# Feed-forward hand-over from up to down projection, modulation-column pacing, and earlier row stores in the final norm

A Trainium2 kernel in Tile, reviewed for correctness before it was run.

## The reference

~~~python
import jax, jax.numpy as jnp
from jax import lax
import numpy as np
D_MODEL = 1024
BATCH = 1
SEQ = 1024
DEPTH = 2
CHUNK = 64
N_A_LAYERS = max(1, DEPTH // 2)
N_B_LAYERS = DEPTH - N_A_LAYERS
A_HEADS = 16
A_HEAD_DIM = D_MODEL // A_HEADS
A_LEFT_CHUNKS = 8
A_BAND = (A_LEFT_CHUNKS + 1) * CHUNK
A_MAX_REL = 2 * CHUNK
B_HEADS = 16
B_NOPE_DIM = 64
B_ROPE_DIM = 32
B_V_DIM = 64
B_Q_LORA = 384
B_KV_LORA = 256
ROPE_THETA = 10000.0
Q_BLOCK = 128
FFN_DIM = 2816
CONV_WIDTH = 3
NORM_EPS = 1e-6
NEG_INF = -1e30
kernel_name = "yoco_chunkrel_mla_convffn_adaln"
def rms_norm(x, g):
    xf = x.astype(jnp.float32)
    y = xf * lax.rsqrt(jnp.mean(xf * xf, axis=-1, keepdims=True) + NORM_EPS)
    return (y * g.astype(jnp.float32)).astype(x.dtype)
def modulate(x, shift, scale):
    return x * (1.0 + scale[:, None, :]) + shift[:, None, :]
def rope_tables(positions):
    half = B_ROPE_DIM // 2
    inv_freq = jnp.power(jnp.float32(ROPE_THETA),
                         -jnp.arange(half, dtype=jnp.float32) * (2.0 / B_ROPE_DIM))
    ang = positions.astype(jnp.float32)[..., None] * inv_freq
    return jnp.cos(ang), jnp.sin(ang)
def apply_rope(t, cos, sin):
    half = t.shape[-1] // 2
    tf = t.astype(jnp.float32)
    t1, t2 = tf[..., :half], tf[..., half:]
    return jnp.concatenate([t1 * cos - t2 * sin, t2 * cos + t1 * sin], axis=-1).astype(t.dtype)
def chunk_rel_attention(hn, wqkv, wo, rel_bias):
    B, S, _ = hn.shape
    nc = S // CHUNK
    qkv = (hn @ wqkv).reshape(B, S, 3, A_HEADS, A_HEAD_DIM)
    q, k, v = qkv[:, :, 0], qkv[:, :, 1], qkv[:, :, 2]
    pad = A_LEFT_CHUNKS * CHUNK
    kp = jnp.pad(k, ((0, 0), (pad, 0), (0, 0), (0, 0)))
    vp = jnp.pad(v, ((0, 0), (pad, 0), (0, 0), (0, 0)))
    qi = jnp.arange(CHUNK)[:, None]
    kj = jnp.arange(A_BAND)[None, :]
    rel = jnp.clip(qi + pad - kj, -A_MAX_REL, A_MAX_REL) + A_MAX_REL
    bias = rel_bias.astype(jnp.float32)[:, rel]
    scale = A_HEAD_DIM ** -0.5
    band_idx = jnp.arange(A_BAND)
    def one_chunk(n):
        start = n * CHUNK
        qc = lax.dynamic_slice_in_dim(q, start, CHUNK, axis=1)
        kc = lax.dynamic_slice_in_dim(kp, start, A_BAND, axis=1)
        vc = lax.dynamic_slice_in_dim(vp, start, A_BAND, axis=1)
        s = jnp.einsum('bqhd,bkhd->bhqk', qc, kc).astype(jnp.float32) * scale + bias[None]
        valid = (start - pad + band_idx) >= 0
        s = jnp.where(valid[None, None, None, :], s, NEG_INF)
        p = jax.nn.softmax(s, axis=-1).astype(vc.dtype)
        return jnp.einsum('bhqk,bkhd->bqhd', p, vc)
    o = lax.map(one_chunk, jnp.arange(nc))
    o = jnp.moveaxis(o, 0, 1).reshape(B, S, A_HEADS * A_HEAD_DIM)
    return o @ wo
def shared_kv(h, c_act, kv_mod_w, kv_mod_b, kv_norm_g, wdkv, kv_lat_norm_g, wuk, wuv, wkr, cos, sin):
    B, S, _ = h.shape
    shift, scale = jnp.split(c_act @ kv_mod_w + kv_mod_b, 2, axis=-1)
    hn = modulate(rms_norm(h, kv_norm_g), shift, scale)
    ckv = rms_norm(hn @ wdkv, kv_lat_norm_g)
    k_nope = (ckv @ wuk).reshape(B, S, B_HEADS, B_NOPE_DIM)
    v = (ckv @ wuv).reshape(B, S, B_HEADS, B_V_DIM)
    k_rope = apply_rope(hn @ wkr, cos, sin)
    return k_nope, k_rope, v
def mla_attention(hn, wdq, q_norm_g, wuq, wqr, wo, k_nope, k_rope, v, cos, sin):
    B, S, _ = hn.shape
    cq = rms_norm(hn @ wdq, q_norm_g)
    q_nope = (cq @ wuq).reshape(B, S, B_HEADS, B_NOPE_DIM)
    q_rope = apply_rope((cq @ wqr).reshape(B, S, B_HEADS, B_ROPE_DIM),
                        cos[:, :, None, :], sin[:, :, None, :])
    key_chunk = jnp.arange(S) // CHUNK
    scale = (B_NOPE_DIM + B_ROPE_DIM) ** -0.5
    def one_block(i):
        start = i * Q_BLOCK
        qn = lax.dynamic_slice_in_dim(q_nope, start, Q_BLOCK, axis=1)
        qr = lax.dynamic_slice_in_dim(q_rope, start, Q_BLOCK, axis=1)
        s = (jnp.einsum('bqhd,bkhd->bhqk', qn, k_nope).astype(jnp.float32)
             + jnp.einsum('bqhd,bkd->bhqk', qr, k_rope).astype(jnp.float32)) * scale
        q_chunk = (start + jnp.arange(Q_BLOCK)) // CHUNK
        mask = key_chunk[None, :] <= q_chunk[:, None]
        s = jnp.where(mask[None, None], s, NEG_INF)
        p = jax.nn.softmax(s, axis=-1).astype(v.dtype)
        return jnp.einsum('bhqk,bkhd->bqhd', p, v)
    o = lax.map(one_block, jnp.arange(S // Q_BLOCK))
    o = jnp.moveaxis(o, 0, 1).reshape(B, S, B_HEADS * B_V_DIM)
    return o @ wo
def conv_ffn(hn, win, conv_w, conv_b, wout):
    S = hn.shape[1]
    u = hn @ win
    up = jnp.pad(u, ((0, 0), (CONV_WIDTH - 1, 0), (0, 0)))
    y = conv_b
    for tap in range(CONV_WIDTH):
        y = y + up[:, tap:tap + S] * conv_w[tap]
    gate, val = jnp.split(y, 2, axis=-1)
    return (jax.nn.silu(gate) * val) @ wout
def setup_inputs(seed: int = 0) -> dict:
    key = jax.random.key(seed)
    ks = iter(jax.random.split(key, 40))
    D = D_MODEL
    def nrm(shape, scale):
        return jax.random.normal(next(ks), shape, jnp.float32) * scale
    def gain(shape):
        return 1.0 + nrm(shape, 0.02)
    x = nrm((BATCH, SEQ, D), 1.0)
    c = nrm((BATCH, D), 1.0)
    positions = (jnp.arange(SEQ, dtype=jnp.int32)[None, :]
                 + jax.random.randint(next(ks), (BATCH, 1), 0, 4096, dtype=jnp.int32))
    return {
        "x": x,
        "c": c,
        "positions": positions,
        "mod_w": nrm((DEPTH, D, 6 * D), 0.5 * D ** -0.5),
        "mod_b": nrm((DEPTH, 6 * D), 0.02),
        "norm1_g": gain((DEPTH, D)),
        "norm2_g": gain((DEPTH, D)),
        "a_wqkv": nrm((N_A_LAYERS, D, 3 * A_HEADS * A_HEAD_DIM), D ** -0.5),
        "a_wo": nrm((N_A_LAYERS, A_HEADS * A_HEAD_DIM, D), (A_HEADS * A_HEAD_DIM) ** -0.5),
        "a_rel_bias": nrm((N_A_LAYERS, A_HEADS, 2 * A_MAX_REL + 1), 0.5),
        "kv_mod_w": nrm((D, 2 * D), 0.5 * D ** -0.5),
        "kv_mod_b": nrm((2 * D,), 0.02),
        "kv_norm_g": gain((D,)),
        "b_wdkv": nrm((D, B_KV_LORA), D ** -0.5),
        "b_kv_lat_norm_g": gain((B_KV_LORA,)),
        "b_wuk": nrm((B_KV_LORA, B_HEADS * B_NOPE_DIM), B_KV_LORA ** -0.5),
        "b_wuv": nrm((B_KV_LORA, B_HEADS * B_V_DIM), B_KV_LORA ** -0.5),
        "b_wkr": nrm((D, B_ROPE_DIM), D ** -0.5),
        "b_wdq": nrm((N_B_LAYERS, D, B_Q_LORA), D ** -0.5),
        "b_q_norm_g": gain((N_B_LAYERS, B_Q_LORA)),
        "b_wuq": nrm((N_B_LAYERS, B_Q_LORA, B_HEADS * B_NOPE_DIM), B_Q_LORA ** -0.5),
        "b_wqr": nrm((N_B_LAYERS, B_Q_LORA, B_HEADS * B_ROPE_DIM), B_Q_LORA ** -0.5),
        "b_wo": nrm((N_B_LAYERS, B_HEADS * B_V_DIM, D), (B_HEADS * B_V_DIM) ** -0.5),
        "f_win": nrm((DEPTH, D, 2 * FFN_DIM), D ** -0.5),
        "f_conv_w": nrm((DEPTH, CONV_WIDTH, 2 * FFN_DIM), CONV_WIDTH ** -0.5),
        "f_conv_b": nrm((DEPTH, 2 * FFN_DIM), 0.02),
        "f_wout": nrm((DEPTH, FFN_DIM, D), FFN_DIM ** -0.5),
        "final_g": gain((D,)),
    }
def reference(x, c, positions, mod_w, mod_b, norm1_g, norm2_g, a_wqkv, a_wo, a_rel_bias,
              kv_mod_w, kv_mod_b, kv_norm_g, b_wdkv, b_kv_lat_norm_g, b_wuk, b_wuv, b_wkr,
              b_wdq, b_q_norm_g, b_wuq, b_wqr, b_wo, f_win, f_conv_w, f_conv_b, f_wout, final_g):
    c_act = jax.nn.silu(c)
    cos, sin = rope_tables(positions)
    h = x
    kv = None
    for l in range(DEPTH):
        mod = c_act @ mod_w[l] + mod_b[l]
        sh1, sc1, g1, sh2, sc2, g2 = jnp.split(mod, 6, axis=-1)
        hn = modulate(rms_norm(h, norm1_g[l]), sh1, sc1)
        if l < N_A_LAYERS:
            mix = chunk_rel_attention(hn, a_wqkv[l], a_wo[l], a_rel_bias[l])
        else:
            j = l - N_A_LAYERS
            mix = mla_attention(hn, b_wdq[j], b_q_norm_g[j], b_wuq[j], b_wqr[j], b_wo[j],
                                kv[0], kv[1], kv[2], cos, sin)
        h = h + g1[:, None, :] * mix
        hn = modulate(rms_norm(h, norm2_g[l]), sh2, sc2)
        h = h + g2[:, None, :] * conv_ffn(hn, f_win[l], f_conv_w[l], f_conv_b[l], f_wout[l])
        if l == N_A_LAYERS - 1:
            kv = shared_kv(h, c_act, kv_mod_w, kv_mod_b, kv_norm_g, b_wdkv, b_kv_lat_norm_g,
                           b_wuk, b_wuv, b_wkr, cos, sin)
    return rms_norm(h, final_g)
_drawn_inputs = setup_inputs
def setup_inputs(seed=0):
    import zlib
    import numpy as np
    out = dict(_drawn_inputs(seed))
    spreads = {}
    factors = {'norm1_g': 8.0,
     'norm2_g': 6.308,
     'a_rel_bias': 3.32,
     'kv_mod_b': 8.0,
     'kv_norm_g': 8.0,
     'b_kv_lat_norm_g': 34.917,
     'b_wkr': 3.607,
     'b_q_norm_g': 8.0,
     'b_wqr': 3.593,
     'f_conv_b': 6.956,
     'final_g': 9.873}
    for name, (base, spread) in spreads.items():
        noise = np.random.default_rng([zlib.crc32(name.encode()), seed]).standard_normal(out[name].shape)
        drawn = base * np.exp(spread * noise) if base else spread * noise
        out[name] = __import__('jax').numpy.asarray(drawn.astype(out[name].dtype))
    for name, factor in factors.items():
        out[name] = (out[name] * factor).astype(out[name].dtype)
    return out
~~~

## The kernel before

This version passed the check below.

Parts that the change does not touch are left out, as marked.

~~~python
import math
from contextlib import ExitStack, nullcontext
import numpy as np
import concourse.bass as bass
import concourse.tile as tile
from concourse import mybir
from concourse.masks import make_identity
from concourse._compat import with_exitstack
F32 = mybir.dt.float32
F32R = mybir.dt.float32r
I32 = mybir.dt.int32
AF = mybir.ActivationFunctionType
ALU = mybir.AluOpType
PSUM = bass.MemoryType.PSUM
DRAM = bass.MemoryType.DRAM
P = 128
D = 1024
S = 1024
KT = D // P
HF = 512
NF = 22
EPS = 1e-6
BIG = 1e30
SH1, SC1, G1, SH2, SC2, G2 = range(6)
CF = dict(gr=0, pw=640, sgA=0, sgB=0, su=0, RB7e=1.5, xsA=0, xsB=0, oB=2, hd=2, hj=1, HJ=0, odA=1, odB=0, bt=1, LA=8, RA=2.9, SKA=2, REA=5, sA=3, tA=2, npTA=4, SKB=3, REB=5, RB=1.2, RBe=1.5, RB0=1.6, v0=1, wd=4, v1=7, sB=2, tB=2, npTB=6, gB=2, npPB=4, HTA=400, HSA=400, HOA=400, HTB=0, HSB=100, HOB=400, ohA=1, ohB=1, rp=0, npSB=3, ordB=3, nsB=2, nwB=3, oFB=1, HN=300, HW=300, kc0=2, kc1=5, fe0=15, fe1=2, fe2=55, fe3=4, pin=1, pm=1, nsq=1, nnt=3, mpF=2, ks=4, rg=9, eo=4, rb0=1, rb1=1, rb2=1, rb3=1, gw=((1, 0),), fv=4, fs=(0, 1, 2, 3), g0=10, g1=1.8, fq=(38, 39, 40, 41, 42, 43, 44, 45, 46, 47, 48, 49, 50, 51, 52, 53, 57, 59, 61, 63), lh=2, ln=8, vp=3, vq=0, LB=2, HP=1000, ra0=2.7, ra1=2.7, ra2=3, ra3=2.5, f0=0.7, wsp=2, L2A=7, L2B=0, eL=255, hm=1, mj=6, sw=256, so=1, xe='AVAVAVAVAAAAAAAA', st='21212121', mg='0000000000000000', pst=3, p0=6, ut=9, w0=9, w1=11, RA7=1, RB7=0.5, ufA=(55, 56, 61, 62), ufB=(56, 58, 63, 63), NA=1, LDA=3, NB=1, LDB=2, fl=4, n0=11, n1=15, n2=6)
class Fill:
    def __init__(self):
        self.q, self.credit = [], 0.0
# ... lines 29 to 38 left out
    def pull(self, n):
        self.credit += n
        while self.credit >= 1:
            self.credit -= 1
            if not self.step():
                self.credit = 0.0
    def until(self, u):
        while any(d <= u for _, d in self.q):
            if not self.step():
                break
            self.credit -= 1
@with_exitstack
def trunk_kernel(
# ... lines 52 to 54 left out
    wdkv, lat_g, wuk, wuv, wkr,
    wdq, q_g, wuq, wqr, b_wo, win, conv_w, conv_b, wout, final_g, inv_freq,
    out,
):
    nc = tc.nc
    V, A, G, T = nc.vector, nc.scalar, nc.gpsimd, nc.tensor
    load = nc.sync.dma_start
    in_order = tc.keep_in_program_order
    ctx.enter_context(tc.manual_schedule(engines={mybir.EngineType.PE}))
    def pool(name, bufs=1, **kw):
        return tc.tile_pool(name=name, bufs=bufs, reuse_waits="tile", **kw)
# ... lines 66 to 71 left out
    dp = ctx.enter_context(tc.tile_pool(name="dp", bufs=1, space=DRAM))
    xT_d = dp.tile([KT, P, S], F32, name="xT_d")
    h0_d = dp.tile([KT, P, S], F32, name="h0_d")
    o_d = [dp.tile([2, KT, P, S], F32, name=f"o_d{l}") for l in range(2)]
    hm_d = [dp.tile([KT, P, S], F32, name=f"hm_d{l}") for l in range(2)]
    g_d = [dp.tile([NF, P, S], F32, name=f"g_d{l}") for l in range(2)]
    ident = cp.tile([P, P], F32, name="ident")
    make_identity(nc, ident)
    ones = cp.tile([P, P], F32, name="ones")
    G.memset(ones, 1.0)
    def vec(name, src, shape):
        t = cp.tile(shape, F32, name=name)
        load(t, src)
        return t
    wp = ctx.enter_context(pool("wp", side="right"))
    c_st = ctx.enter_context(ExitStack())
    crow = c_st.enter_context(pool("crow", side="right")).tile([P, D], F32, name="crow")
# ... lines 89 to 91 left out
    mods = cp.tile([P, 112], F32, name="mods")
    def mod(l, j):
        return mods[:, l * 48 + j * 8 : l * 48 + j * 8 + 8]
    def mod_column(pl, n, tag, bufs, w=HF, hold=lambda op: op, hold_load=None):
        parts = pl.tile([P, 1], F32, tag="parts", name="parts", bufs=2) if w < D else None
        tiles = []
        for z in range(D // w):
            t = pl.tile([P, w], F32, tag=tag, name="mw", bufs=bufs)
# ... lines 100 to 109 left out
    class Columns:
        def __init__(self, pl, cols, bufs):
            self.pl, self.cols, self.bufs, self.wait = pl, list(cols), bufs, []
        def step(self):
            while self.wait:
                self.wait.pop(0)()
            for _ in range(min(self.bufs // 2, len(self.cols))):
                self.wait.append(mod_column(self.pl, self.cols.pop(0), "mrw", self.bufs, HF, tc.keep_in_program_order if CF["hm"] else lambda op: op))
    def gain(name, g, sc):
        t = cp.tile([P, KT], F32, name=name)
# ... lines 120 to 123 left out
    def w_pair(name="w"):
        t = wp.tile([P, 2, D], F32R, tag="w", name=name, bufs=3)
        return t[:, 0], t[:, 1]
    def loader(st_pool, w_pool, width, nst, nw, tag="w", stage=1024):
        def go(src, n, pin=False, prepare=None, hold_load=lambda op: op, pooled=False):
            st = st_pool.tile([P, stage], F32, tag="wst", name="wst", bufs=nst)
# ... lines 130 to 134 left out
            else:
                h = w_pool.tile([P, width], F32R, tag=tag + "H", name="wH", bufs=nw)
                lo = w_pool.tile([P, width], F32R, tag=tag + "L", name="wL", bufs=nw)
# ... lines 138 to 166 left out
    def tmp512(np_, bufs=CF["nnt"]):
        return np_.tile([P, HF], F32, tag="nt", name="nt", bufs=bufs)
# ... lines 169 to 174 left out
    def square_into(np_, acc, src, first):
        if first:
            A.activation(acc, src, AF.Square)
        else:
            sq = np_.tile([P, HF], F32, tag="sq", name="sq", bufs=CF["nsq"])
# ... lines 180 to 186 left out
    def rstd_from(np_, ss, dim, psf, dst):
        v, r, t = (np_.tile([P, 4], F32, tag=f"n4{z}", name="n4", bufs=2) for z in "vrt")
# ... lines 189 to 206 left out
    def rstd_col(pl, ss, n):
        V.tensor_scalar(ss, ss, 1.0 / D, EPS, op0=ALU.mult, op1=ALU.add)
        rs = pl.tile([P, n], F32, tag="rs", name="rs", bufs=2)
        rt = pl.tile([P, n], F32, tag="rt", name="rt", bufs=2)
# ... lines 211 to 214 left out
    def hn_tiles(hf):
        return (
            hp_.tile([P, KT, HF], F32R, tag=f"hnH{hf}", name=f"hnH{hf}"),
            hp_.tile([P, KT, HF], F32R, tag=f"hnL{hf}", name=f"hnL{hf}"),
# ... lines 219 to 229 left out
    def scores(ap, pss, npP, npS, i, k0, score, in1, small, put):
# ... lines 231 to 233 left out
        pt = ap.tile([P, n], F32, tag="ps" if small else "p", name="p", bufs=npS if small else npP)
        m = ap.tile([P, 2], F32, tag="m", name="m", bufs=4)
        for z in range(sp):
            if z:
                yield
            s = pss.tile([P, HF], F32, tag="s", name="s")
# ... lines 240 to 244 left out
        l = ap.tile([P, 1], F32, tag="l", name="l", bufs=4)
        A.activation(pt, pt, AF.Exp, bias=m[:, sp - 1 : sp], scale=-1.0, accum_out=l)
        rl = ap.tile([P, 1], F32, tag="rl", name="rl", bufs=4)
# ... lines 248 to 262 left out
    def attention(units, ap, pss, pst, pso, npP, npS, npT, kt_lo, env, skew, fill, rate, before, begin, done, lead=0, reach=3, wide=0):
# ... lines 264 to 286 left out
        def emit_t(u, gr):
            pT = pst.tile([P, HF], F32, tag="t", name="pT")
# ... lines 289 to 292 left out
            tt = ap.tile([P, 2, HF], F32R, tag="pT", name="pTs", bufs=npT)
# ... lines 294 to 297 left out
        def emit_v(u, gr, tt, first, last):
            if first:
                pos[u] = pso.tile([P, HF], F32, tag="o", name="po")
# ... lines 301 to 313 left out
            if last:
                with urgent(CF['HO' + (ph)]):
                    tmp = ap.tile([P, 256], F32, tag="otmp", name="otmp", bufs=CF["bt"])
# ... lines 317 to 385 left out
    def store_o(ap, l, pair, j, oF, rows):
        stored[l, pair, j // 2] = stored.get((l, pair, j // 2), 0) + 1
        oh = ap.tile([P, 256], F32R, tag="oh", name="oh", bufs=1)
        ol = ap.tile([P, 256], F32R, tag="ol", name="ol", bufs=1)
# ... lines 390 to 396 left out
    def new_h(pl):
        return [[pl.tile([P, HF], F32, tag="h", name=f"h{hf}_{m}", bufs=18) for m in range(KT)] for hf in (0, 1)]
    def banks_of(ps, tag, bufs, name):
        return lambda: ps.tile([P, HF], F32, tag=tag, name=name, bufs=bufs)
# ... lines 401 to 410 left out
    class Projection:
# ... lines 412 to 416 left out
        def prefetch(self):
            for m in range(3):
                self.ws[m] = load_w(self.wo[m], 1024)
        def fetch(self, hf, ks):
            self.o.append(hn_tiles(hf))
            self.todo += [(hf, k) for k in ks]
# ... lines 423 to 439 left out
        def finish(self, hT, np_, src):
            l, hn = self.l, [None, None]
            with ExitStack() as st:
# ... lines 443 to 450 left out
                acc = [np_.tile([P, HF], F32, tag=f"acc{hf}", name="acc") for hf in range(2)]
# ... lines 452 to 485 left out
    kr_d = dp.tile([32, 2, S], F32R, name="kr_d")
    trig_d = dp.tile([2, P, S], F32, name="trig_d")
    def trig_table(pl):
        wk4 = pl.tile([P, 4, P], F32, tag="mrw", name="wk4", bufs=2)
        ang, nn, pi = wk4[:, 0], wk4[:, 1], wk4[:, 2].bitcast(I32)
        load(pi, positions)
        rc = pl.tile([P, 1], F32, name="rc")
# ... lines 493 to 505 left out
        hpi = pl.tile([P, 1], F32, name="hpi")
        G.memset(hpi, math.pi / 2)
        tr = pl.tile([P, 4, P], F32, tag="mrw", name="tr", bufs=2)
# ... lines 509 to 526 left out
    th = pp.tile([P, D], F32, tag="xw", name="th", bufs=13)
    A.activation(th, crow, AF.Tanh, scale=0.5)
    V.scalar_tensor_tensor(crow, th, 1.0, crow, op0=ALU.add, op1=ALU.mult)
    A.activation(pp.tile([P, 1], F32, name="warm"), th[:, 0:1], AF.Sqrt, scale=0.0)
    g1v = cp.tile([P, KT], F32, name="ga1")
# ... lines 532 to 540 left out
    def x_pairs(n):
        for i in range(n, n + 4):
            xt = pp.tile([P, D], F32, tag="xw", name="xt", bufs=13)
            in_order(load(xt, x[i * P : (i + 1) * P, :]))
            xts.append(xt)
    def x_stats(hf):
        w = CF['sw']
        s4 = pp.tile([P, 4, D // w], F32, tag="s4", name="s4", bufs=2)
        for n in range(4):
            for z in range(D // w):
                sq = pp.tile([P, w], F32, tag="sq", name="sq", bufs=4)
# ... lines 552 to 559 left out
        ss = pp.tile([P, 4], F32, tag="ss", name="ss", bufs=2)
        rb = pp.tile([P, HF], F32, tag="rb", name="rb", bufs=2)
        with urgent(CF['HP']):
            V.tensor_reduce(ss, s4, axis=mybir.AxisListType.X, op=ALU.add)
            spreads.append(rstd_from(pp, ss, D, lambda: psp.tile([P, HF], F32, tag="x", name="psn", bufs=2), rb))
        rbs.append(rb)
    xT = px.tile([P, KT, S], F32, name="xT")
    def x_turn(i):
        for z in range(2):
            ps = psp.tile([P, 4, P], F32, tag=f"a{(2 * i + z) % 6 if i < 6 else (1, 3, 5, 1)[2 * i + z - 12]}", name="psr")
# ... lines 570 to 575 left out
    def normed(q, hf):
        for k in (2 * q, 2 * q + 1):
# ... lines 578 to 584 left out
            split(hn[hf][0][:, k], hn[hf][1][:, k], t2, A, V if CF['eL'] >> (2 * q + hf) & 1 else G)
    def pro_gemm(ks, ns):
        for k in ks:
            for i, (u, v) in enumerate(((0, 0), (1, 0), (0, 1))):
# ... lines 589 to 594 left out
    def load_w0(z):
        zs, sts = slice(z * HF, z * HF + HF), []
        for which in (1, 2, 0):
            if z == 0 and which:
                st = wp.tile([P, D], F32, tag="wst", name="w0s", bufs=2)
            else:
                st = pp.tile([P, D], F32, tag="xw", name="w0s", bufs=13)
# ... lines 602 to 607 left out
    def acc_of(n):
        return psp.tile([P, HF], F32, tag=f"a{n}", name="acc")
# ... lines 610 to 654 left out
    A.activation(pp.tile([P, 1], F32, name="warm"), rbs[1][:, 0:1], AF.Exp, scale=0.0)
# ... lines 656 to 659 left out
    with ExitStack() as st:
        ap = st.enter_context(pool("attA"))
        mp = st.enter_context(pool("mpA"))
        psg = lambda: psA.tile([P, HF], F32, tag="g", name="pg", bufs=2)
        class Tagged:
            def __init__(self, tag, bufs):
                self.tag, self.bufs = tag, bufs
            def tile(self, shape, dt, tag, name):
                return psA.tile(shape, dt, tag=self.tag, name=name, bufs=self.bufs)
# ... lines 669 to 684 left out
        def new_heads(pair):
            ka = [ap.tile([P, S], F32R, tag="KA", name="KA", bufs=4) for _ in range(2)]
            heads[pair] = [[[None, None], [None, None]], [[None, None], [None, None]], ka, None]
        def take(pair, which, hf, ps):
            qa, qb, ka, vst = heads[pair]
            if which == 0:
                for e in range(2):
                    qa[e][hf] = ap.tile([P, HF], F32R, tag="QA", name="QA", bufs=5)
                    qb[e][hf] = ap.tile([P, HF], F32R, tag="QB", name="QB", bufs=5)
# ... lines 694 to 696 left out
            else:
                if hf == 0:
                    vst = heads[pair][3] = ap.tile([P, KT, 2, P], F32R, tag="vst", name="vst", bufs=2)
                vf = ap.tile([P, HF], F32, tag="vf", name="vf", bufs=2)
                A.copy(vf, ps)
                later.append((vf, vst, hf))
        def v_turn():
            while later:
                vf, vst, hf = later.pop(0)
                pT = pst.tile([P, 4, P], F32, tag="t", name="pvT")
# ... lines 707 to 733 left out
        def load_bias(pair, e, eng=V):
            bt = ap.tile([P, 640], F32, tag="bias", name="bias", bufs=2)
# ... lines 736 to 771 left out
        def done(unit, add):
            pair, j, e = unit
            if e == 0:
                oFs[j] = ap.tile([P, 256], F32, tag="oF", name="oF", bufs=2)
# ... lines 776 to 790 left out
    def new_h(pl):
        return [[pl.tile([P, HF], F32, tag="h", name=f"h{hf}_{m}", bufs=18) for m in range(KT)] for hf in (0, 1)]
    def ffn(hT, l, hn, norm1, fp, psf, hpool, extra=None, tail=None, ahead=(), finale=None):
        cw = fp.tile([P, 3, 44], F32, name="cw")
        load(cw, conv_w[:, l])
        cb = fp.tile([P, 44], F32, name="cb")
        load(cb, conv_b[:, l])
        psg = lambda: psf.tile([P, HF], F32, tag="g", name="pg", bufs=2)
        bank = lambda tag: psf.tile([P, HF], F32, tag=tag, name="pu", bufs=2)
        def side():
            if extra:
                extra[0].step()
        def stage(f):
            g = wp.tile([P, D], F32, tag="wst", name="wst", bufs=2)
            load(g, win[l, f, 0])
            v = fp.tile([P, D], F32, tag="st2", name="wst", bufs=2)
            load(v, win[l, f, 1])
            return g, v
        def single():
            t = fp.tile([P, 2, HF], F32R, tag="ws", name="ws", bufs=4)
# ... lines 811 to 813 left out
        def operands(st, eng=G):
# ... lines 815 to 819 left out
            H, L = w_pair()
# ... lines 821 to 828 left out
            H, L = w_pair()
# ... lines 830 to 836 left out
        def token_sums():
            low, high = [t[:4] for t in hT], [t[4:] for t in hT]
            tops = [fp.tile([P, 4, HF], F32R, tag="TH", name="TH", bufs=3) for _ in range(3)] + [hn[1][0]]
            ops = (6, 5, 7, 4)
            def parts(k, n, x):
                lo = hpool.tile([P, HF], F32R, tag="h", name="TL", bufs=18)
                split(tops[n][:, k], lo, x, A, V)
                rhs.setdefault(ops[n], []).append((tops[n][:, k], lo))
            for k in range(4):
                x11, x21, x12, x22 = low[0][k], high[0][k], low[1][k], high[1][k]
                for n, (o, p, q) in enumerate(((x11, x12, x11), (x12, x22, x12), (x22, x22, x11), (x21, x21, x22))):
                    V.tensor_tensor(o, p, q, op=ALU.subtract)
                for n, x in enumerate((x22, x11, x12)):
                    parts(k, n, x)
            for i, z, k0 in ((1, 0, 0), (2, 0, 4), (3, 1, 4)):
                rhs[i] = [(hn[z][0][:, k0 + k], hn[z][1][:, k0 + k]) for k in range(4)]
            return rushed(lambda: [parts(k, 3, high[0][k]) for k in range(4)])
        def product(ps, lhs, i, fresh):
            for k in range(4):
                for n, (a, b) in enumerate(((0, 0), (0, 1), (1, 0))):
                    T.matmul(
                        ps, lhs[a][:, k * P : (k + 1) * P], rhs[i][k][b],
                        start=fresh and k == 0 and n == 0, stop=k == 3 and n == 2, skip_group_check=True,
                    )
        def u_tiles():
            return [fp.tile([P, S], F32, tag=t, name=t, bufs=2) for t in ("ug", "uv")]
        def conv(f, us, pin=False):
            ys = []
            for z, u in enumerate(us):
                y, ci = fp.tile([P, S], F32, tag=f"y{z}", name="y", bufs=1), z * NF + f
                ys.append(y)
                centre = A.activation(y, u, AF.Identity, bias=cb[:, ci : ci + 1], scale=cw[:, 2, ci : ci + 1])
                if pin and not z:
                    in_order(centre)
            for z, (u, y) in enumerate(zip(us, ys)):
                ci = z * NF + f
                for tap in (1, 0):
                    d = 2 - tap
# ... lines 875 to 879 left out
            V.tensor_tensor(ys[1], ys[0], ys[1], op=ALU.mult)
            load(g_d[l][f], ys[1])
        lo, hi = slice(0, HF), slice(HF, S)
        def up(f, ops):
            ug, uv = u_tiles()
            X, Z, Y = bank("X"), bank("Z"), bank("Y")
            b = hpool.tile([P, HF], F32, tag="h", name="b", bufs=18)
            def out(fn, *a, **k):
                with urgent(1000):
                    fn(*a, **k)
            product(X, ops[1], 1, True)
            out(A.copy, ug[:, lo], X)
            product(Z, ops[2], 2, True)
            out(V.tensor_tensor, ug[:, lo], Z, ug[:, lo], op=ALU.add)
            before_up.pop(2, lambda: None)()
            product(X, ops[6], 6, False)
            out(A.copy, ug[:, hi], X)
            before_up.pop(1, lambda: None)()
            product(Y, ops[5], 5, True)
            out(A.copy, b, Y)
            before_up.pop(5, lambda: None)()
            product(X, ops[7], 7, False)
            out(A.copy, uv[:, hi], X)
            product(Y, ops[3], 3, False)
            out(V.tensor_tensor, ug[:, hi], Y, ug[:, hi], op=ALU.add)
            G.tensor_tensor(uv[:, hi], uv[:, hi], b, op=ALU.add)
            product(X, ops[4], 4, False)
            out(A.copy, uv[:, lo], X)
            conv(f, (ug, uv))
        gs, wos, held = {}, {}, {}
        def double(tag):
            if tag not in held or len(held[tag]) == 0:
                t = hp_.tile([P, 4, S], F32R, tag=tag, name="row2")
                held[tag] = [(t[:, 0], t[:, 1]), (t[:, 2], t[:, 3])]
            return held[tag].pop(0)
        def place(f, what):
            late, j = f >= NF - 2, (f - 2) % 8
            if late and finale:
                return double("hnH1" if what == "g" else "hnL1")
            if f < 2 or (j in (4, 5) and not late):
                return double("hnH0" if what == "g" else "hnL0")
            if j in (2, 3) and not late:
                return double("hnH1" if what == "g" else "hnL1")
            if what == "g" and f == NF - 1:
                return [fp.tile([P, S], F32R, tag="ws", name="g", bufs=4) for _ in range(2)]
            if late or j == 7:
                tags, bufs = (("y0", "y1"), 1) if what == "g" else (("ug", "uv"), 2)
                return [fp.tile([P, S], F32R, tag=t, name=what, bufs=bufs) for t in tags]
            if what == "w":
                return w_pair()
            t = fp.tile([P, 2, S], F32R, tag="TH", name="g", bufs=3)
            return t[:, 0], t[:, 1]
        def fetch(f):
            for what, rows, width in (("g", g_d[l][f], S), ("w", wout[l, f * P : (f + 1) * P, :], D)):
                pl, tag = (fp, "st2") if what == "g" else (wp, "wst")
                st = pl.tile([P, width], F32, tag=tag, name=tag, bufs=2)
                load(st, rows)
                if what == "w" and finale and f >= NF - 2:
                    finale.scale(st)
                h, lo = place(f, what)
                (gs if what == "g" else wos)[f] = h, lo
                A.copy(h, st)
                for z in range(2):
# ... lines 943 to 945 left out
        st = fp.tile([P, D], F32, tag="st2", name="wst", bufs=2)
        load(st, win[l, 0, 1])
        quad = [single(), single()]
        for z in range(2):
# ... lines 950 to 956 left out
        sts = {}
        for n, (hf, (f, z)) in enumerate((hf, t) for hf in range(2) for t in tiles):
            ps, a = bank("XYZ"[n % 3]), act(hn[hf])
            for k in range(KT):
                for i, (j, rhs_k) in enumerate(((0, a[0]), (0, a[1]), (1, a[0]))):
                    T.matmul(ps, weight(f, z, j, k), rhs_k(k), start=k == 0 and i == 0, stop=k == KT - 1 and i == 2)
                if n == 0 and k == 3:
# ... lines 964 to 976 left out
        last_sum()
        before_up, ops_next = {1: lambda: conv(1, us[1], True)}, []
        for f in range(2, NF):
            cur = ops
            if f == 2:
                before_up[5] = lambda: ops_next.append(operands(sts.pop(3)))
            elif f + 1 < NF:
                ops = operands(sts.pop(f + 1))
            if f + 2 < NF:
                sts[f + 2] = stage(f + 2)
            if f == NF - 1:
                before_up[2] = lambda: [fetch(n) for n in range(2)]
            up(f, cur)
            if f == 2:
                ops = ops_next.pop()
            if extra:
                next(extra[1], None)
            side()
            side()
        turn = [0]
        def any_bank():
            turn[0] += 1
            return psf.tile([P, HF], F32, tag=("g", "Z", "Y", "X")[turn[0] % 4], name="pg", bufs=2)
        def down(fs, m, hf):
            ms, ts = slice(m * P, (m + 1) * P), halves(hf)
            ps = any_bank()
            mms = [(wos[f][i], gs[f][j], ts) for f in fs for i, j in ((0, 0), (0, 1), (1, 0))]
            for i, (lhs, r, t) in enumerate(mms):
                T.matmul(ps, lhs[:, ms], r[:, t], start=i == 0, stop=i == len(mms) - 1)
            with urgent(CF['HW']):
                V.scalar_tensor_tensor(hT[hf][m], ps, mod(l, G2)[:, m : m + 1], hT[hf][m], op0=ALU.mult, op1=ALU.add)
        cuts = (0, 2, 6, 10, 14, 18, 20) if finale else (0, 2, 6, 10, 14, 18, 19, 22)
        chunks = [range(a, b) for a, b in zip(cuts, cuts[1:])]
        last = len(chunks) - 1
        hT[:] = new_h(hpool)
        reload = [(hf, m) for hf in range(2) for m in range(KT)]
        def load_h(n):
            for hf, m in reload[:n]:
                load(hT[hf][m], hm_d[l][m, :, halves(hf)])
            del reload[:n]
        load_h(3)
        if finale:
            finale.make_row(fp, any_bank)
        steps_ahead = dict(zip(((last - 1, 4), (last - 1, 12), (last, 3)), ahead))
        for c, fs in enumerate(chunks):
            coming = list(chunks[c + 1]) if c < last else [NF - 2, NF - 1] if finale else []
            for n in range(16):
                hf, m = divmod(n, KT)
                if coming and (n % 2 == 0 if c == 0 else n % 3 == 1):
                    fetch(coming.pop(0))
                load_h(2)
                if (c, n) in steps_ahead:
                    steps_ahead[c, n](any_bank)
                down(fs, m, hf)
                if tail and c == last:
                    tail(hf, m, n, any_bank)
                if n % 2:
                    side()
                if finale and c == last and hf == 1:
                    if m == 0:
                        finale.plan(gs, wos, (NF - 2, NF - 1), fp, any_bank)
                    finale.step()
        if finale:
            finale.run()
    latg = vec("latg", lat_g, [P, 2])
    qg = vec("qg", q_g, [P, 3])
# ... lines 1043 to 1049 left out
    acc = [npool.tile([P, HF], F32, tag=f"acc{hf}", name="acc") for hf in range(2)]
    with ExitStack() as st:
        fp = st.enter_context(pool("ffn0"))
        mp = st.enter_context(pool("mpF"))
        psf = st.enter_context(pool("psf0", space=PSUM))
        extra = Columns(mp, range(40, 112), 2)
# ... lines 1056 to 1058 left out
        gkv = cp.tile([P, KT], F32, name="gkv")
        gb1 = cp.tile([P, KT], F32, name="gb1")
        wbs = cp.tile([P, 6], F32, name="wbs")
        def folded(src, gv, sh):
            nfold.append(0)
            col = wbs[:, len(nfold) - 1 : len(nfold)]
            def prepare(st):
                acc1 = npool.tile([P, P], F32, tag="mv", name="mv", bufs=1)
# ... lines 1067 to 1072 left out
                for k in range(KT):
                    sk = st[:, k * P : (k + 1) * P]
                    V.tensor_scalar(sk, sk, gv[:, k : k + 1], None, op0=ALU.mult)
                folds.append((acc1, col))
            return load_w(src, 1024, CF['pin'], prepare), col
        def fold_columns(psf):
            while folds:
# ... lines 1080 to 1083 left out
        def tail0(hf, m, n, psg):
            square_into(npool, acc[hf], hT[hf][m], m == 0)
            load(h0_d[m, :, halves(hf)], hT[hf][m])
            if m == 0:
                hx[hf] = hn_tiles(hf)
            split(hx[hf][0][:, m], hx[hf][1][:, m], hT[hf][m], A if m % 4 else V, G if m % 4 else V)
            if n == CF['n0']:
                nxt.append(rstd_of(npool, psg, acc[0], D))
            if n == CF['n1']:
                nxt.pop()()
        wk = []
        def ahead_step(src, psg):
            if not wk:
                for t, g, sc in ((gkv, 4, mods[:, 104:112]), (gb1, 1, mod(1, SC1))):
                    V.scalar_tensor_tensor(t, sc, 1.0, ng[:, g], op0=ALU.add, op1=ALU.mult)
# ... lines 1099 to 1105 left out
    ckH = bp.tile([P, 2, S], F32R, name="ckH")
    ckL = bp.tile([P, 2, S], F32R, name="ckL")
    swap = [(i + 16) % 32 for i in range(32)]
    def rope(pl, src, hf, dH, dL, bias=0.0, on=0):
        ts = halves(hf)
        raw = pl.tile([P, HF], F32, tag="wh", name="rraw", bufs=CF['nwB'])
# ... lines 1112 to 1115 left out
        sh = pl.tile([P, HF], F32, tag="wh", name="rsh", bufs=CF['nwB'])
        V.stream_shuffle(sh, raw, mask=swap)
        for n, (t, trig) in enumerate(((raw, trig_d[0, :, ts]), (sh, trig_d[1, :, ts]))):
            tg = bp.tile([P, HF], F32, tag="trig", name="trig", bufs=2)
# ... lines 1120 to 1123 left out
    def load_half(src, n, pl, width, bufs):
        st = pl.tile([P, width], F32, tag="wh", name="wh", bufs=bufs)
        load(st[:, :n], src)
        w = wp.tile([P, S], F32R, tag="wst", name="whl", bufs=2)
# ... lines 1128 to 1132 left out
    def v_gen(g, load_b, psg, w=None):
        vt = hp_.tile([P, KT, 4, P], F32R, tag="hnH1" if g % 2 == 0 else "hnL1", name="vt")
# ... lines 1135 to 1150 left out
    def new_k(pair, cq):
        heads[pair] = [None, None]
        for e in (1, 0):
            t = {"k": wp.tile([P, 2, S], F32R, tag="w", name="tk", bufs=3)}
# ... lines 1155 to 1187 left out
    with ExitStack() as st:
        kp = st.enter_context(pool("kv"))
        psk = st.enter_context(pool("psk", space=PSUM))
        psg = lambda: psk.tile([P, HF], F32, tag="g", name="pg", bufs=6)
        psn = lambda: psk.tile([P, HF], F32, tag="n", name="pn", bufs=2)
# ... lines 1193 to 1201 left out
        def scaled(hf, ps, tag):
            raw = kp.tile([P, HF], F32, tag=tag, name="raw", bufs=1)
# ... lines 1204 to 1206 left out
        def collect(hf, ps, w, tag, m, into):
            raw = scaled(hf, ps, f"{tag}{hf}{m}")
            la = into[1] if m else kp.tile([P, HF], F32, tag=f"la{tag}{hf}", name="la", bufs=1)
# ... lines 1210 to 1212 left out
            else:
                sq = kp.tile([P, HF], F32, tag="lsq", name="lsq", bufs=1)
# ... lines 1215 to 1230 left out
        def cq_tiles():
            if not cq:
                cq.append(hp_.tile([P, 4, S], F32R, tag="hnH0", name="cqH"))
                cq.append(hp_.tile([P, 4, S], F32R, tag="hnL0", name="cqL"))
# ... lines 1235 to 1297 left out
    with ExitStack() as st:
        ap = st.enter_context(pool("attB"))
        psg = lambda: psB.tile([P, HF], F32, tag="g", name="pg", bufs=CF['gB'])
        class TaggedB:
            def __init__(self, tag, bufs):
                self.tag, self.bufs = tag, bufs
            def tile(self, shape, dt, tag, name):
                return psB.tile(shape, dt, tag=self.tag, name=name, bufs=self.bufs)
# ... lines 1306 to 1308 left out
        mask = ap.tile([P, 576], F32, name="mask")
# ... lines 1310 to 1323 left out
        def new_q(pair):
            for e in (1, 0):
                t = heads[pair][e]
                t["q"] = ap.tile([P, 2, S], F32R, tag="tq", name="tq", bufs=3)
# ... lines 1328 to 1358 left out
        def begin(u):
# ... lines 1360 to 1369 left out
            elif pair < 7:
                g0, g1 = head_gens(pair + 1)
                fill.add([g0], 8 * pair + 8 - CF['hd'])
                fill.add([g1], 8 * pair + 9 - CF['hd'])
        def done(unit, add):
            pair, j, e = unit
            oF = ap.tile([P, 256], F32, tag="oF", name="oF", bufs=CF['oFB'])
            rows = slice(64 * e, 64 * e + 64)
            add(oF[rows, :])
            store_o(ap, 1, pair, j, oF, rows)
        vg1 = v_gen(1, None, psg, early["v1"])
        def rest():
            yield from qr_part(0, 1, early["r"])
# ... lines 1383 to 1385 left out
        q_rope(0, 0)
        for _ in range(CF['vq']):
            next(vg1)
        run(head_part(0, "q", 0, early["q"], psg, cq))
        for _ in range(CF['vp'] - CF['vq']):
            next(vg1)
        fill.add([rest()], 4)
        fill.add([vg1], 16)
        jo = ((0, 1, 2, 3), (3, 0, 2, 1), (3, 2, 1, 0), (1, 3, 0, 2), (0, 3, 1, 2), (2, 0, 3, 1), (1, 2, 0, 3), (0, 2, 1, 3))[CF['ordB']]
        eo = (1, 0)
        units = [(0, j, e) for js in ((1, 0), (3, 2)) for e in eo for j in js]
        units += [(pair, j, e) for pair in range(1, 8) for e in eo for j in jo]
        def rate(u):
            if u >= 56:
                return CF['RB7']
            return CF['RB0'] if u < 4 else (CF['RB7e'] if u % 8 == 7 else CF['RBe'] if u % 8 > 3 else CF['RB']) * CF[f'rb{units[u][1]}']
        attention(units, ap, pss, pst, pso, CF['npPB'], CF['npSB'], CF['npTB'], lambda i: 0, env, CF['SKB'], fill, rate, before, begin, done, CF['LB'], CF['REB'], CF['wd'])
        while fill.step():
            pass
        pr.pump()
        assert not pr.todo
    b_st.close()
    n2 = ctx.enter_context(ExitStack())
    npool = n2.enter_context(pool("norm1"))
    h1p = n2.enter_context(pool("h1"))
    hT = new_h(h1p)
    hn, norm1 = pr.finish(hT, npool, h0_d)
    ps_st.close()
    with ExitStack() as st:
        fp = st.enter_context(pool("ffn1"))
        psf = st.enter_context(pool("psf1", space=PSUM))
        class Finale:
            def make_row(self, fp, psg):
                self.row = fp.tile([P, D], F32, tag="ug", name="g2row", bufs=2)
# ... lines 1420 to 1427 left out
                    zs = slice(z * HF, z * HF + HF)
                    G.tensor_tensor(st[:, zs], st[:, zs], self.row[:, zs], op=ALU.mult)
            def plan(self, gs, wos, fs, fp, psg):
                self.gs, self.wos, self.fs, self.fp, self.psg, self.fg = gs, wos, fs, fp, psg, None
                self.res, self.sums = {}, npool.tile([P, 2, 8], F32, name="sums")
                blocks = [(hf, q) for hf in range(2) for q in range(4)]
                halves_ = [(hf, q, z) for hf, q in blocks for z in range(2)]
                self.todo = [lambda i=i: self.turn(*i) for i in halves_]
                self.todo += [lambda i=i: self.product(*i) for i in halves_[:8]]
                self.rest = [(self.product, i) for i in halves_[8:]]
            def step(self):
                if self.todo:
                    self.todo.pop(0)()
            def turn(self, hf, q, z):
                if hf == 0:
                    if z == 0:
                        t = self.fp.tile([P, D], F32, tag="ws", name="res", bufs=4)
                        self.res[hf, q] = [t[:, :HF], t[:, HF:]]
                else:
                    t = h1p.tile([P, HF], F32, tag="h", name="res", bufs=18)
                    self.res.setdefault((hf, q), []).append(t)
                ps = self.psg().rearrange("p (a b) -> p a b", b=P)
                for c4 in range(4):
                    T.transpose(ps[:, c4], hT[hf][4 * z + c4][:, q * P : (q + 1) * P], ident)
                (A.copy if (q + z) % 2 else V.tensor_copy)(self.res[hf, q][z], ps.rearrange("p a b -> p (a b)"))
            def product(self, hf, q, z):
                ps = self.psg()
                ts = slice(hf * HF + q * P, hf * HF + (q + 1) * P)
                mms = [(self.gs[f][i], self.wos[f][j]) for f in self.fs for i, j in ((0, 0), (1, 0), (0, 1))]
                for i, (lhs, rhs) in enumerate(mms):
                    T.matmul(
                        ps, lhs[:, ts], rhs[:, z * HF : z * HF + HF], start=i == 0, stop=i == len(mms) - 1
                    )
                r, s3 = self.res[hf, q][z], self.sums[:, z, 4 * hf + q : 4 * hf + q + 1]
                with urgent(CF['HW']):
                    V.tensor_tensor(r, ps, r, op=ALU.add)
                    junk = npool.tile([P, HF], F32, tag="sq", name="junk", bufs=CF["nsq"])
                    A.activation(junk, r, AF.Square, accum_out=s3)
            def store(self, n0, n1):
                ss = npool.tile([P, n1 - n0], F32, name=f"ss{n0}")
                with urgent(CF['HW']):
                    V.tensor_tensor(ss, self.sums[:, 0, n0:n1], self.sums[:, 1, n0:n1], op=ALU.add)
                    rs = rstd_col(npool, ss, n1 - n0)
                for n in range(n0, n1):
                    rn = rs[:, n - n0 : n - n0 + 1]
                    for z in range(2):
                        r, zs = self.res[n // 4, n % 4][z], slice(z * HF, z * HF + HF)
                        if n < CF['fv'] and z == 0:
                            A.activation(r, r, AF.Identity, scale=rn)
                            G.tensor_tensor(r, r, self.fg[:, zs], op=ALU.mult)
                        else:
                            V.scalar_tensor_tensor(r, r, rn, self.fg[:, zs], op0=ALU.mult, op1=ALU.mult)
                        load(out[n * P : (n + 1) * P, zs], r)
            def run(self):
                while self.todo:
                    self.step()
                self.fg = self.fp.tile([P, D], F32, tag="y1", name="fg", bufs=1)
                load(self.fg, final_g)
                self.store(0, 4)
                n0 = 4
                for n, (fn, i) in enumerate(self.rest):
                    fn(*i)
                    if n % 2 and n // 2 in CF['fs']:
                        self.store(n0, 5 + n // 2)
                        n0 = 5 + n // 2
        ffn(hT, 1, hn, norm1, fp, psf, h1p, finale=Finale())
def _layout(i):
    f = np.ascontiguousarray
# ... lines 1496 to 1504 left out
    inv = np.power(np.float32(10000.0), -half * np.float32(2.0 / 32)).astype(np.float32)
    wi = i["f_win"].reshape(2, KT, P, 2, NF, P).transpose(0, 4, 3, 2, 1, 5).reshape(2, NF, 2, P, KT * P)
    mw = np.concatenate([i["mod_w"][0], i["mod_w"][1], i["kv_mod_w"]], axis=1).reshape(KT, P, -1)
    mw = mw.reshape(D, 112, P).transpose(1, 2, 0)
    return {
# ... lines 1510 to 1522 left out
        "wkr": stat(np.tile(i["b_wkr"], (1, 4)))[0],
# ... lines 1524 to 1531 left out
        "wout": i["f_wout"],
        "final_g": f(np.broadcast_to(i["final_g"][None], (P, D))),
        "inv_freq": f(np.tile(inv, 8)[:, None]),
    }
_OUT = ((1, S, D), "float32")
def kernel(**inputs):
# ... lines 1538 to 1541 left out
    for name, a in _layout({k: np.asarray(v) for k, v in inputs.items()}).items():
        a = np.ascontiguousarray(a)
        arrays[f"in_{name}_dram"] = a
        args.append(nc.dram_tensor(f"in_{name}_dram", a.shape, mybir.dt.from_np(a.dtype), kind="ExternalInput").ap())
    o = nc.dram_tensor("out_dram", (S, D), F32, kind="ExternalOutput").ap()
# ... lines 1547 to 1551 left out
~~~

## The change

The change smooths the hand-over between the Strassen-style up projection and the down projection. It fetches the third g/wout pair during the last up block, shifts the next fetches earlier, and leaves the modulation-column work out of that stretch. Both centre-tap activations of the early convolution keep their program order. In the last layer, `final_g` is loaded when the finale is planned, and the first four row blocks are normalised and stored in two pairs between products instead of in one group afterwards.

~~~diff
--- before.py
+++ after.py
@@ -21,9 +21,9 @@
 NF = 22
 EPS = 1e-6
 BIG = 1e30
 SH1, SC1, G1, SH2, SC2, G2 = range(6)
-CF = dict(gr=0, pw=640, sgA=0, sgB=0, su=0, RB7e=1.5, xsA=0, xsB=0, oB=2, hd=2, hj=1, HJ=0, odA=1, odB=0, bt=1, LA=8, RA=2.9, SKA=2, REA=5, sA=3, tA=2, npTA=4, SKB=3, REB=5, RB=1.2, RBe=1.5, RB0=1.6, v0=1, wd=4, v1=7, sB=2, tB=2, npTB=6, gB=2, npPB=4, HTA=400, HSA=400, HOA=400, HTB=0, HSB=100, HOB=400, ohA=1, ohB=1, rp=0, npSB=3, ordB=3, nsB=2, nwB=3, oFB=1, HN=300, HW=300, kc0=2, kc1=5, fe0=15, fe1=2, fe2=55, fe3=4, pin=1, pm=1, nsq=1, nnt=3, mpF=2, ks=4, rg=9, eo=4, rb0=1, rb1=1, rb2=1, rb3=1, gw=((1, 0),), fv=4, fs=(0, 1, 2, 3), g0=10, g1=1.8, fq=(38, 39, 40, 41, 42, 43, 44, 45, 46, 47, 48, 49, 50, 51, 52, 53, 57, 59, 61, 63), lh=2, ln=8, vp=3, vq=0, LB=2, HP=1000, ra0=2.7, ra1=2.7, ra2=3, ra3=2.5, f0=0.7, wsp=2, L2A=7, L2B=0, eL=255, hm=1, mj=6, sw=256, so=1, xe='AVAVAVAVAAAAAAAA', st='21212121', mg='0000000000000000', pst=3, p0=6, ut=9, w0=9, w1=11, RA7=1, RB7=0.5, ufA=(55, 56, 61, 62), ufB=(56, 58, 63, 63), NA=1, LDA=3, NB=1, LDB=2, fl=4, n0=11, n1=15, n2=6)
+CF = dict(gr=0, pw=640, sgA=0, sgB=0, su=0, RB7e=1.5, xsA=0, xsB=0, oB=2, hd=2, hj=1, HJ=0, odA=1, odB=0, bt=1, LA=8, RA=2.9, SKA=2, REA=5, sA=3, tA=2, npTA=4, SKB=3, REB=5, RB=1.2, RBe=1.5, RB0=1.6, v0=1, wd=4, v1=7, sB=2, tB=2, npTB=6, gB=2, npPB=4, HTA=400, HSA=400, HOA=400, HTB=0, HSB=100, HOB=400, ohA=1, ohB=1, rp=0, npSB=3, ordB=3, nsB=2, nwB=3, oFB=1, HN=300, HW=300, kc0=2, kc1=5, fe0=15, fe1=2, fe2=55, fe3=4, pin=1, pm=1, nsq=1, nnt=3, mpF=2, ks=4, rg=9, eo=4, rb0=1, rb1=1, rb2=1, rb3=1, gw=((1, 0),), fv=4, fs=(1, 2, 3), g0=10, g1=1.8, fq=(38, 39, 40, 41, 42, 43, 44, 45, 46, 47, 48, 49, 50, 51, 52, 53, 57, 59, 61, 63), lh=2, ln=8, vp=3, vq=0, LB=2, HP=1000, ra0=2.7, ra1=2.7, ra2=3, ra3=2.5, f0=0.7, wsp=2, L2A=7, L2B=0, eL=255, hm=1, mj=6, sw=256, so=1, xe='AVAVAVAVAAAAAAAA', st='21212121', mg='0000000000000000', pst=3, p0=6, ut=9, w0=9, w1=11, RA7=1, RB7=0.5, ufA=(55, 56, 61, 62), ufB=(56, 58, 63, 63), NA=1, LDA=3, NB=1, LDB=2, fl=4, n0=11, n1=15, n2=6)
 class Fill:
     def __init__(self):
         self.q, self.credit = [], 0.0
     def add(self, gens, due=0):
@@ -865,9 +865,9 @@
             for z, u in enumerate(us):
                 y, ci = fp.tile([P, S], F32, tag=f"y{z}", name="y", bufs=1), z * NF + f
                 ys.append(y)
                 centre = A.activation(y, u, AF.Identity, bias=cb[:, ci : ci + 1], scale=cw[:, 2, ci : ci + 1])
-                if pin and not z:
+                if pin:
                     in_order(centre)
             for z, (u, y) in enumerate(zip(us, ys)):
                 ci = z * NF + f
                 for tap in (1, 0):
@@ -984,16 +984,17 @@
                 ops = operands(sts.pop(f + 1))
             if f + 2 < NF:
                 sts[f + 2] = stage(f + 2)
             if f == NF - 1:
-                before_up[2] = lambda: [fetch(n) for n in range(2)]
+                before_up |= {2: lambda: [fetch(n) for n in range(2)], 5: lambda: fetch(2)}
             up(f, cur)
             if f == 2:
                 ops = ops_next.pop()
             if extra:
                 next(extra[1], None)
-            side()
-            side()
+            if f < NF - 2:
+                side()
+                side()
         turn = [0]
         def any_bank():
             turn[0] += 1
             return psf.tile([P, HF], F32, tag=("g", "Z", "Y", "X")[turn[0] % 4], name="pg", bufs=2)
@@ -1018,9 +1019,9 @@
         if finale:
             finale.make_row(fp, any_bank)
         steps_ahead = dict(zip(((last - 1, 4), (last - 1, 12), (last, 3)), ahead))
         for c, fs in enumerate(chunks):
-            coming = list(chunks[c + 1]) if c < last else [NF - 2, NF - 1] if finale else []
+            coming = list(chunks[c + 1])[c == 0 :] if c < last else [NF - 2, NF - 1] if finale else []
             for n in range(16):
                 hf, m = divmod(n, KT)
                 if coming and (n % 2 == 0 if c == 0 else n % 3 == 1):
                     fetch(coming.pop(0))
@@ -1029,9 +1030,9 @@
                     steps_ahead[c, n](any_bank)
                 down(fs, m, hf)
                 if tail and c == last:
                     tail(hf, m, n, any_bank)
-                if n % 2:
+                if n % 2 and c:
                     side()
                 if finale and c == last and hf == 1:
                     if m == 0:
                         finale.plan(gs, wos, (NF - 2, NF - 1), fp, any_bank)
@@ -1427,14 +1428,19 @@
                 for z in range(2):
                     zs = slice(z * HF, z * HF + HF)
                     G.tensor_tensor(st[:, zs], st[:, zs], self.row[:, zs], op=ALU.mult)
             def plan(self, gs, wos, fs, fp, psg):
-                self.gs, self.wos, self.fs, self.fp, self.psg, self.fg = gs, wos, fs, fp, psg, None
+                self.gs, self.wos, self.fs, self.fp, self.psg = gs, wos, fs, fp, psg
                 self.res, self.sums = {}, npool.tile([P, 2, 8], F32, name="sums")
                 blocks = [(hf, q) for hf in range(2) for q in range(4)]
                 halves_ = [(hf, q, z) for hf, q in blocks for z in range(2)]
                 self.todo = [lambda i=i: self.turn(*i) for i in halves_]
-                self.todo += [lambda i=i: self.product(*i) for i in halves_[:8]]
+                for n, i in enumerate(halves_[:8]):
+                    self.todo.append(lambda i=i: self.product(*i))
+                    if n % 4 == 3:
+                        self.todo.append(lambda n=n: self.store(n // 2 - 1, n // 2 + 1))
+                self.fg = fp.tile([P, D], F32, tag="y1", name="fg", bufs=1)
+                load(self.fg, final_g)
                 self.rest = [(self.product, i) for i in halves_[8:]]
             def step(self):
                 if self.todo:
                     self.todo.pop(0)()
@@ -1480,11 +1486,8 @@
                         load(out[n * P : (n + 1) * P, zs], r)
             def run(self):
                 while self.todo:
                     self.step()
-                self.fg = self.fp.tile([P, D], F32, tag="y1", name="fg", bufs=1)
-                load(self.fg, final_g)
-                self.store(0, 4)
                 n0 = 4
                 for n, (fn, i) in enumerate(self.rest):
                     fn(*i)
                     if n % 2 and n // 2 in CF['fs']:
~~~

## The check

The check is the build for the chip, then a run in the instruction-level simulator with its race detector on. The run must end, and the outputs must be finite and agree with the reference within bounds. The ways it can end:

A. it passes
B. a data race: two accesses to the same memory (SBUF, PSUM or DRAM) that nothing orders, a PSUM bank conflict among them
C. a semaphore race: a wait that different increments can meet, or an increment or clear that is not ordered with a wait and can change what the wait sees
D. deadlock or hang: instructions wait on each other for ever, whether the build finds the cycle, the simulator stops, or the run times out
E. NaN or inf turns up in an output or on the way
F. wrong values: finite, but they differ from the reference by more than the check allows
G. a read of memory that was never written or still holds another tile's data, or an access out of bounds
H. the build refuses the kernel: no space, an operand or instruction that the hardware rules do not allow, or a check of the builder such as low-precision accumulation
I. the chip stops the program with an error

## The review, before the run

**Modulation columns (least trusted).** `Columns(mp, range(40, 112), 2)` issues `min(2 // 2, ...)` = 1 column per step. The previous column is finished at the next step, so 72 columns need 73 steps.

- The first reader of the last columns is `ahead_step` at chunk `(last - 1, 4)` = (5, 4). It reads `mods[:, 104:112]` into `gkv`.
- Visible steps before that point used to be 20·2 + 5·8 + 2 = 82.
- With `if f < NF - 2` and `if n % 2 and c` they are 18·2 + 4·8 + 2 = 70.
- The total over the layer is 36 + 48 = 84, so every column is written eventually. The deadline at (5, 4) is three steps short on visible calls alone.
- The eight-tile loop for f = 0, 1 has its tail left out, and so do the lines after `extra = Columns(...)`. One `side()` per tile there gives 78 and closes the gap.
- If there are fewer than three hidden steps, columns 109 to 111 are read before they are written and NaN enters `gkv`.

No shown line closes this.

**fetch(2) inside up(21).** `place(2, ...)` gives g a `TH` slot and w a `w_pair`.

- `TH` has 3 slots, held by `tops[0..2]` for products 6, 5 and 7. Key 5 is popped after products 6 and 5 are issued, so two slots free from earlier PE work. Product 7 does not depend on the fetch.
- `w` has 3 slots. Judging by the two visible `w_pair()` calls in `operands`, block 21 holds two pairs and block 20's are released, so one is free.
- `st2` and `wst` have two slots each. The third fetch waits for fetch(0)'s copies, which are earlier in program order.
- `g_d[l][2]` was stored by `conv(2)` long before, and Tile orders the DRAM read after that write.
- No slot cycle found.

**Fetch list.** `list(chunks[c + 1])[c == 0 :]` is `[3, 4, 5]` for c = 0 and the full list otherwise. Nothing is fetched twice or lost. fetch(4) and fetch(5) now reuse `hnH1`/`hnL1` two trips earlier, but up(21)'s products 3 and 4 still precede them in program order.

**before_up.** `|=` rebinds in the scope that owns the name and updates the dict that `up` closes over. Keys 2 and 5 are each popped once. Older entries were consumed at f = 2.

**Pinned centres.** The second centre writes `y1` (bufs=1), so it waits for `conv(0)`'s store `load(g_d[l][f], ys[1])`. All of `conv(0)` precedes it in program order and needs nothing later on ACT. This may cost time but makes no cycle.

**final_g load.** `fg` takes `y1` in `plan`, at hf 1, m 0 of the last chunk.

- The last holder of `y1` is `gs[17]` (j = 7), read in chunk 14..17 and finished before the chunk 18..19.
- Blocks 20 and 21 go to `hnH1`/`hnL1` under `finale`.
- The `row` tile uses `ug`, so it does not clash.

**Store coverage.**

- n = 3 gives `store(0, 2)` and n = 7 gives `store(2, 4)`. Each follows both z products of its rows.
- With `fs=(1, 2, 3)` the remainder gives `store(4, 6)`, `store(6, 7)` and `store(7, 8)`. Every row is stored exactly once.
- The eight `step()` calls inside the last chunk run only the hf = 0 turns. hf = 1 turns and all products and stores happen in `run`, when `hT[1]` is final.

**Slots in the stores.** The `ss{n0}` names stay distinct. `rs` and `rt` have two buffers and widths of at most 2. Products write `sums` columns that the preceding store does not read, and Tile tracks those regions.

**PSUM and numerics.** Bank rotation, `start`/`stop` flags and arithmetic are unchanged, and PE stays in program order. Grouping the row statistics by two instead of four does not alter any value.

The one open item is the number of hidden column steps. The before version had generous slack, and the tile loop for f = 0, 1 is a natural place for more `side()` calls.

Chances: A 62%, B 2%, C 1%, D 6%, E 14%, F 3%, G 8%, H 3%, I 1%.

Forecast: A

## The result

The version read memory that it had not written, or went out of bounds.

~~~text
RuntimeError: Attempt to read data for sbuf tensor mods_92 (id: 11) accessed memory that's partially uninitialized
~~~

## The repair

A later version passed the same check. Against the failing version:

~~~diff
--- before.py
+++ after.py
@@ -1025,19 +1025,19 @@
                 hf, m = divmod(n, KT)
                 if coming and (n % 2 == 0 if c == 0 else n % 3 == 1):
                     fetch(coming.pop(0))
                 load_h(2)
                 if (c, n) in steps_ahead:
                     steps_ahead[c, n](any_bank)
                 down(fs, m, hf)
                 if tail and c == last:
                     tail(hf, m, n, any_bank)
-                if n % 2 and c:
+                if c and n % 4 != 3:
                     side()
                 if finale and c == last and hf == 1:
                     if m == 0:
                         finale.plan(gs, wos, (NF - 2, NF - 1), fp, any_bank)
                     finale.step()
         if finale:
             finale.run()
     latg = vec("latg", lat_g, [P, 2])
     qg = vec("qg", q_g, [P, 3])
~~~

## Why

**The fault.** The modulation columns of the next stage are produced too slowly for their first reader. Two lines of the change cause it: the guard `if f < NF - 2:` around the two `side()` calls in the up loop, and `if n % 2 and c:` in the down loop.

`extra = Columns(mp, range(40, 112), 2)` has 72 columns to make. Each `step()` first runs the closures in `self.wait`, then starts `min(self.bufs // 2, len(self.cols))` new columns, which is one. Step k therefore starts column 39 + k, up to step 72, and from step 2 on finishes column 38 + k. Column 111 starts at step 72 and is finished at step 73.

**The reader.** Layer 0 has no `finale`, so `cuts` has eight entries. There are seven chunks and `last` is 6. The first key of `steps_ahead` is `(last - 1, 4)`, that is chunk 5, n = 4. If `ahead` holds calls to `ahead_step`, as its name and its `psg` argument suggest, the first of them runs there. With `wk` empty it reads `mods[:, 104:112]` to build `gkv`.

**The count of visible steps before that read:**

- Before the change: 20 × 2 in the up loop, 8 in each of chunks 0 to 4, and n = 1, 3 in chunk 5. That is 82, nine more than the 73 needed.
- After the change: f = 2 to 19 give 36, chunks 1 to 4 give 32, and chunk 5 gives 2. That is 70.

The change took away 4 + 8 = 12 steps from a margin of nine. After 70 steps column 109 has started but its closure has not run, and columns 110 and 111 have not started. The read of 104 to 111 then covers written and unwritten columns together. That fits the message "partially uninitialized" for `mods_92`. The "92" belongs to the tensor's printed name; nothing shown makes it a column number.

This is a fault of program order, not of scheduling. The read is traced before the writes of the last columns, so tracking dependences can only make those later writes wait for the read.

The other visible readers are early enough. `down` uses `mod(l, G2)`, columns 40 to 47, finished by step 9. `mod(1, SC1)` is columns 56 to 63, finished by step 25. The later steps of the layer, 84 visible steps in all, would still have made every column, but after the reader.

**The repair.** One line changes: `if n % 2 and c:` becomes `if c and n % 4 != 3:`. A chunk now makes 12 steps instead of 8. The count before (5, 4) is 36 + 48 + 3 = 87, which is 14 more than needed. Column 111 is finished in program order before `gkv` is built, so the repair cures the fault and does not merely quiet the check. It keeps chunk 0 and the last two up blocks free of column work.

The repaired version passed with the rest of the change in place: the pinned centres, the third fetch, the shortened `coming` list, the early `final_g` load and the new store order. None of those has to do with this failure.

**Not settled.** The end of `mod_column`, the end of the loop for f = 0 and 1, and the lines after `extra = Columns(...)` are not printed. If this is the failing read, they supplied at most two further steps. Exactly which of columns 109 to 111 were unwritten is not shown.

## On a chip

Yes, by the code: `gkv` would be built from whatever bytes lay in the unwritten columns of `mods`, because the later writes come after the read in program order. Up to three of its eight columns, and so the shared key and value path, would be scaled wrongly, with nothing in the code to stop it. No run on a chip is shown.

## The review in hindsight

The review found the cause and its numbers: 73 steps needed, 70 visible, reader at (5, 4). It still forecast a pass.

The step that went wrong is "One `side()` per tile there gives 78 and closes the gap." That was a supposition about lines not printed, and the review itself said "No shown line closes this." The closing remark "The before version had generous slack" was not worked out. By its own count the slack was 82 − 73 = 9, and the two guards remove 4 + 8 = 12 steps. On the visible code the change overdraws the margin, and nothing visible supports the missing three.

It also named the symptom as NaN entering `gkv` and put 14% on E against 8% on G. The read of `mods` that takes in unwritten columns was itself refused as an uninitialised read, and that came first.

The findings on slots, the fetch list, `final_g` and store coverage fit the repaired version, which kept those lines and passed.

## What to carry to other kernels

When background work is advanced by calls scattered through other loops, treat each first reader as a deadline: count the calls before it and compare them with the steps needed, including the extra step that finishes the last item. A total that suffices by the end of the phase proves nothing about a reader in its middle. When a change removes calls, subtract them from the old margin; here 12 came off a visible margin of 9. Dependence tracking does not help, since a write traced after the read can only wait for it.
